# A change to a kernel

A Trainium2 kernel in raw Bass. Each change is traced through the code before it is run; then its result is given, and at the end why.

## The inputs

From the reference program:

~~~python
D_MODEL = 1024
BATCH = 1
SEQ = 1024
DEPTH = 1
DEC_BATCH = 8
DEC_SEQ = 1
PAST_LEN = 1024
PAGE_SIZE = 128
DIL_GROUPS = ((128, 1), (512, 4), (2048, 16))
N_GROUPS = len(DIL_GROUPS)
HEADS_PER_GROUP = 4
ATT_HEADS = N_GROUPS * HEADS_PER_GROUP
ATT_HEAD_DIM = 64
ATT_WIDTH = ATT_HEADS * ATT_HEAD_DIM
ATT_OUT_WIDTH = HEADS_PER_GROUP * ATT_HEAD_DIM
ALIBI_EXP = 8.0
DN_HEADS = 4
DN_HEAD_DIM = 128
DN_WIDTH = DN_HEADS * DN_HEAD_DIM
DN_CONV = 4
DN_CHUNK = 64
DT_MIN = 1e-3
DT_MAX = 1e-1
D_FF = 2816
FFN_CONV = 3
DEEPNORM_ALPHA = (2 * DEPTH) ** 0.25
DEEPNORM_BETA = (8 * DEPTH) ** -0.25
LN_EPS = 1e-5
RMS_EPS = 1e-6
OFF_DN_QKV = 3 * ATT_WIDTH
OFF_DN_Z = OFF_DN_QKV + 3 * DN_WIDTH
OFF_DN_BETA = OFF_DN_Z + DN_WIDTH
OFF_DN_A = OFF_DN_BETA + DN_HEADS
OFF_GATE = OFF_DN_A + DN_HEADS
IN_WIDTH = OFF_GATE + 2 * D_MODEL
kernel_name = 'hybrid_dilated_attn_gated_deltanet_convffn_deepnorm_step'
~~~

The reference program's inputs, by name, type and shape:

~~~text
x_prompt: float32 [1, 1024, 1024]
x_sample: float32 [8, 1, 1024]
cache_kv_w128: float32 [1, 8, 128, 2, 4, 64]
cache_kv_w512: float32 [1, 8, 512, 2, 4, 64]
cache_kv_w2048: float32 [1, 8, 1024, 2, 4, 64]
state_dn_conv: float32 [1, 8, 3, 1536]
state_dn_S: float32 [1, 8, 4, 128, 128]
state_ffn_conv: float32 [1, 8, 2, 2816]
w_in: float32 [1, 1024, 6408]
w_dn_conv: float32 [1, 4, 1536]
dn_a_log: float32 [1, 4]
dn_dt_bias: float32 [1, 4]
dn_onorm_w: float32 [1, 128]
w_att_out: float32 [1, 256, 1024]
w_dn_out: float32 [1, 512, 1024]
w_o: float32 [1, 1024, 1024]
ln1_g: float32 [1, 1024]
ln1_b: float32 [1, 1024]
w_up: float32 [1, 1024, 5632]
w_ffn_conv: float32 [1, 3, 2816]
b_ffn_conv: float32 [1, 2816]
w_down: float32 [1, 2816, 1024]
ln2_g: float32 [1, 1024]
ln2_b: float32 [1, 1024]
~~~

## The kernel

This version passes the check below. Parts that the changes do not touch are left out, as marked.

~~~python
import numpy as np
import concourse.bass as bass
from concourse import mybir
from contextlib import ExitStack
F32 = mybir.dt.float32
F32R = mybir.dt.float32r
ALU = mybir.AluOpType
ACT = mybir.ActivationFunctionType
AX = mybir.AxisListType
P = 128
D_MODEL, SEQ, SAMPLES = 1024, 1024, 8
D_FF = 2816
DIL = ((128, 1), (512, 4), (2048, 16))
GROUPS, HPG, HD = 3, 4, 64
ATT_W = GROUPS * HPG * HD
DN_H, DN_D = 4, 128
TOK = SEQ + SAMPLES
THIRDS = 3
TW = TOK // THIRDS
KT = D_MODEL // P
FT = D_FF // P
OFF_DN = 3 * ATT_W
OFF_Z = OFF_DN + 3 * DN_H * DN_D
OFF_BA = OFF_Z + DN_H * DN_D
OFF_GATE = OFF_BA + 2 * DN_H
ALPHA = 2.0 ** 0.25
LN_EPS, RMS_EPS = 1e-5, 1e-6
NEG = -1e30
N_CONSTS = 4
CONV_STEPS = 16
FFN_STEPS = 12
SMALL_0, SMALL_S, DN_STEPS = 5, 17, 18
BLOCKS = 8
TILES = SEQ // P
PAST = (128, 512, 1024)
SKEYS = (8, 8, 4)
SK = sum(SKEYS)
U_BLK = 10
U_DN = 18
U_Z = U_DN + 12
U_GATE = U_Z + DN_H
U_BRANCH = U_GATE + 16
EARLY = 4
SINGLE = 4
U_MIX = U_BRANCH + KT
U_FFN = U_MIX + KT
PIECES = (8, 8, 6)
WINDOWS = TILES + 1
LAST_USED = 3 * (U_FFN - U_BRANCH + len(PIECES) * KT)
UNITS = U_FFN + sum(2 * n + KT for n in PIECES)
U_LAST = UNITS - KT
C_ID, C_DNW, C_FFW, C_FFB, C_G1, C_B1, C_ON, C_R, C_END = np.cumsum(
    [0, P, 12 * 4, FT * 3, FT, KT, KT, 1, P]).tolist()
HB = P // 2
D_TRI, D_NEG, D_STR, D_ONE, D_LEV, D_IDH, D_END = np.cumsum([0, P, P, P, P, 6 * HB, HB]).tolist()
def third(j):
    return slice(j * TW, (j + 1) * TW)
def build(nc, I, O):
    ctx = ExitStack()
    with ctx:
        def sem(name):
            return ctx.enter_context(nc.semaphore(name))
        def held(stack, name, shape, dt=F32):
            return stack.enter_context(nc.sbuf_tensor(name, shape, dt))
        att_scr = nc.dram_tensor("att_scr", [GROUPS, SEQ, HPG * 66], F32).ap()
        dn_scr = nc.dram_tensor("dn_scr", [16, P, SEQ + P], F32).ap()
        gate_scr = nc.dram_tensor("gate_scr", [16, P, TOK], F32).ap()
        xh = held(ctx, "xh", [P, KT, TOK], F32R)
        xl = held(ctx, "xl", [P, KT, TOK], F32R)
        stage = held(ctx, "stage", [P, 2, KT * P])
        wh = held(ctx, "wh", [P, 2, KT * P], F32R)
        wl = held(ctx, "wl", [P, 2, KT * P], F32R)
        cst = held(ctx, "cst", [P, C_END])
        ident = cst[:, C_ID:C_ID + P]
        mhalf = held(ctx, "mhalf", [P, 64])
        babuf = held(ctx, "babuf", [P, 8, 9, DN_H])
        early = ExitStack()
        with early:
            qkv = held(early, "qkv", [P, 18, TOK])
            q_st = held(early, "q_st", [P, 2, P])
            k_st = held(early, "k_st", [P, 2, 2, P])
            v_st = held(early, "v_st", [P, 2, P])
            bias = held(early, "bias", [P, 4, 2, P])
            sb = held(early, "sb", [P, 4, 2, P])
            pb = held(early, "pb", [P, 4, 2, P])
            pts = held(early, "pts", [P, 8, P])
            vtok = held(early, "vtok", [P, 2, 256])
            obuf = held(early, "obuf", [P, 2, 4, 66])
            nmax = held(early, "nmax", [P, 4])
            pre = held(early, "pre", [P, 2, 3 + TOK])
            cb = held(early, "cb", [P, TOK])
            thb = held(early, "thb", [P, TOK])
            tails = held(early, "tails", [P, 12, 11])
            sconv = held(early, "sconv", [P, 12, SAMPLES, 3])
            wba = held(early, "wba", [P, KT, 8])
            bac = held(early, "bac", [P, 2, DN_H])
        xraw = qkv[:, 10:18, :]
        middle = ExitStack()
        with middle:
            oh = held(middle, "oh", [P, 6, TOK], F32R)
            ol = held(middle, "ol", [P, 6, TOK], F32R)
            with ExitStack() as part:
                gates = held(part, "gates", [P, 2, 2, TOK])
            gth = held(middle, "gth", [P, 2, TOK])
            with ExitStack() as part:
                sq = held(part, "sq", [SAMPLES, 3, 3, 256])
                qb = held(part, "qb", [P, 3, 256])
                ssc = held(part, "ssc", [P, SK, 4])
                sbias = held(part, "sbias", [P, SK, 4])
                og = held(part, "og", [P, 3, 256])
                rt = held(part, "rt", [P, SAMPLES])
                sm = held(part, "sm", [P, 16, 4])
# ... lines 113 to 123 left out
            with part:
# ... lines 125 to 128 left out
                ET = held(part, "ET", [P, 4, P])
# ... lines 130 to 138 left out
                X, Y = four(kbT[:, 0:4 * HB]), four(flat4(sq2[:, 4:8, :])[:, 0:4 * HB])
# ... lines 140 to 171 left out
        U = ctx.enter_context(nc.psum_tensor("U", [P, 3, 512], F32))
        B34 = ctx.enter_context(nc.psum_tensor("B34", [P, 2, 512], F32))
        B56 = ctx.enter_context(nc.psum_tensor("B56", [P, 2, 512], F32))
        B7 = ctx.enter_context(nc.psum_tensor("B7", [P, 512], F32))
# ... lines 176 to 232 left out
        GT = (0, 12, 6)
        ALL_QKV = 3 * U_DN
        def pairs(eng, first, count):
            with eng.Fori(0, count // 2) as i:
                for half in (0, 1):
                    yield i * 2 + (first + half), half, i
        def peeled(first, count):
            for n in range(first, first + count):
                yield n, n % 2, None
        def after(eng, s, n):
            if not (isinstance(n, int) and n <= 0):
                eng.wait_ge(s, n)
        def bulk(eng):
            yield from peeled(0, 2)
            yield from pairs(eng, 2, U_BLK - 2)
        class Steps:
            def __init__(self, eng, s):
                self.eng, self.s, self.base, self.n = eng, s, 0, 0
            def item(self, index, per):
                self.base, self.n, self.per = index * per, 0, per
            def link(self, ins):
                self.n += 1
                ins.then_inc(self.s, 1)
                self.eng.wait_ge(self.s, self.base + self.n)
# ... lines 257 to 275 left out
        def cols(tiles, g, n):
            if g == 0:
                return tiles[:, :, bass.ds(n * P, P)]
            v = tiles.rearrange("p j (i d) -> p j d i", d=DIL[g][1])
            if g == 1:
                return v[:, :, bass.ds(n[0], 1), n[1] * P:(n[1] + 1) * P].squeeze(2)
            return v[:, :, bass.ds(n * 2, 2), :]
        def packed(t, g):
            return t.rearrange("p j (d i) -> p j d i", d=2) if g == 2 else t
        def stored_before(b, par, g, n):
            if g == 0:
                return (b - par) * 8
            if g == 1:
                return n[0] * 16 + 64
            return (n - par) * 16 + 128
        LO, HI = slice(0, HB), slice(HB, P)
        def half_blocks():
            for h in range(DN_H):
                for r in (LO, HI):
                    yield h, r, slice(h * HB, (h + 1) * HB)
        QUARTERS = 18
        LEVELS = 6
        class Beside:
            def __init__(self, u, par, units, quarter, start_unit):
                self.u, self.par, self.units, self.quarter, self.start_unit, self.c = (
                    u, par, units, quarter, start_unit, 0)
            def run(self, n):
                end = min(self.c + n, QUARTERS * self.units)
                for c in range(self.c, end):
                    x, q = c // QUARTERS, c % QUARTERS
                    if q == 0:
                        self.start_unit(self.u + x, (self.par + x) % 2)
                    self.quarter(self.u + x, (self.par + x) % 2, q // 6, q % 6)
                self.c = end
            def some(self, two, one):
                self.run(two if self.units == 2 else one)
            def rest(self):
                self.run(QUARTERS * self.units)
        def tiles(eng):
            for t in range(SINGLE):
                yield t, U_GATE + EARLY + t, t % 2, 1
            for t in range(SINGLE, TILES):
                yield t, U_GATE + EARLY + SINGLE + (t - SINGLE) * 2, 0, 2
        def window(t):
            return t % 2, slice(t * P, min((t + 1) * P, TOK)), min(P, TOK - t * P)
        BESIDE_LAST = 5
        def last_slices():
            follows = {(1, 1): 0, (1, 5): 1, (2, 0): 2, (2, 3): 3, (2, 6): 4}
            for j in range(THIRDS):
                for f in range(KT):
                    yield j, f, j * KT + f, follows.get((j, f))
        def pieces():
            f0, u0, before = 0, U_FFN, 3 * (U_FFN - U_BRANCH)
            for n in PIECES:
                yield n, f0, u0, before
                f0, u0, before = f0 + n, u0 + 2 * n + KT, before + 3 * KT
        block = ctx.enter_context(nc.Block())
        @block.sync
        def _(sp):
            for i in range(4):
                sp.dma_start(xraw[:, 2 * i:2 * i + 2, :], I["xT"][:, 2 * i:2 * i + 2, :]).then_inc(x_in[i], 16)
                if i < 2:
                    sp.dma_start(stage[:, i, :], I["wu"][i]).then_inc(w_in[i], 16)
            def load(u, par):
                sp.wait_ge(w_lo, u - 1)
                sp.dma_start(stage[:, par, :], I["wu"][bass.ds(u, 1)].squeeze(0)).then_inc(w_in[par], 16)
            sp.dma_start(dn_scr[0:12, :, TOK:SEQ + P], I["wu"][0:12, :, 0:SEQ + P - TOK]).then_inc(pad_stored, 16)
            sp.dma_start(O["dnrows"], I["dnrows"][:, 1:3, :]).then_inc(shifted, 16)
            sp.dma_start(O["ffnrows"], I["ffnrows"][:, 1:2, :]).then_inc(shifted, 16)
            for u, par, _ in bulk(sp):
                load(u + 2, par)
            def next_bias(g):
                sp.wait_ge(biased, g * BLOCKS)
                sp.dma_start(bias[:], I["bias"][g]).then_inc(bias_in, 16)
                if g == 2:
                    sp.wait_ge(taken, ALL_QKV)
                    for grp in range(GROUPS):
                        keep = min(DIL[grp][0], SEQ)
                        sp.dma_start(O[f"kv{grp}"], qkv[:, GT[grp] + 2:GT[grp] + 6, SEQ - keep:TOK]).then_inc(
                            kv_stored, 16)
            def rows_out(f):
                sp.wait_ge(conv_out, f + 2)
                sp.dma_start(dn_scr[bass.ds(f, 1), :, 0:TOK].squeeze(0), thb[:]).then_inc(conv_stored, 16)
            for b, par, g, n, prev, kind in blocks_of(sp, next_bias):
                load(b + (U_BLK + 2), par)
                if kind != "att" and not (isinstance(b, int) and b == BLOCKS):
                    rows_out(b - (BLOCKS + 1))
                sp.wait_ge(o_taken, b + 1)
                src = obuf[:, par, :, :].rearrange("p h c -> p (h c)")
                if g == 0:
                    sp.dma_start(att_scr[0][bass.ds(b * P, P), :], src).then_inc(o_stored[par], 16)
                elif g == 1:
                    dst = att_scr[1].rearrange("(i d) c -> d i c", d=4)
                    sp.dma_start(dst[bass.ds(n[0], 1), par * P:(par + 1) * P, :].squeeze(0), src).then_inc(
                        o_stored[par], 16)
                else:
                    dst = att_scr[2].rearrange("(i d) c -> d i c", d=16)
                    for r in range(2):
                        sp.dma_start(dst[bass.ds(n * 2 + r, 1)].squeeze(0), src[64 * r:64 * r + 64, :]).then_inc(
                            o_stored[par], 16)
            rows_out(2 * BLOCKS - 1)
            sp.dma_start(O["dnconv"], tails[:]).then_inc(tail_stored, 16)
            sp.wait_ge(conv_stored, 16 * 16)
            sp.wait_ge(tail_stored, 16)
            for par in (0, 1):
                sp.wait_ge(o_stored[par], 16 * (4 + 4 + 8))
            sp.wait_ge(pv_done, 24)
            sp.wait_ge(conv_out, 17)
            k0 = 0
            for g in (0, 2, 1):
                src = I[f"cache{g}"].rearrange("b (c j d) e -> (b c) j d e", c=16, d=DIL[g][1])
                sp.dma_start(kvc[:, k0:k0 + SKEYS[g], 0, :], src[:, :, 0, 0:256]).then_inc(samp_in, 16)
                k0 += SKEYS[g]
            sp.wait_ge(kv_stored, 48)
            sp.wait_ge(samp_act, 1)
            sp.dma_start(sbias[:], I["sbias"]).then_inc(samp_in, 16)
            sp.dma_start(rt[:], I["rt"]).then_inc(samp_in, 16)
            load(U_GATE + 2, 0)
            k0 = 0
            for g in (0, 2, 1):
                src = I[f"cache{g}"].rearrange("b (c j d) e -> (b c) j d e", c=16, d=DIL[g][1])
                sp.dma_start(kvc[:, k0:k0 + SKEYS[g], 1, :], src[:, :, 0, 256:512]).then_inc(values_in, 16)
                k0 += SKEYS[g]
            def gate_out(u, par):
                sp.wait_ge(taken, (u + 1) * 3)
                sp.dma_start(gate_scr[bass.ds(u - U_GATE, 1)].squeeze(0), gth[:, par, :]).then_inc(gate_stored[par], 16)
            for x in range(EARLY - 1):
                load(U_GATE + 3 + x, (x + 1) % 2)
                gate_out(U_GATE + x, x % 2)
            sp.wait_ge(samp_pe, 6)
            sp.dma_start(dcst[:], I["dcst"]).then_inc(dcst_in, 16)
            def rows_in(t):
                sp.dma_start(dnin[:], dn_scr[0:12, :, bass.ds(t * P, P)].rearrange("f p t -> p f t")).then_inc(
                    dn_in, 16)
            sp.wait_ge(pad_stored, 16)
            rows_in(0)
            gate_out(U_GATE + EARLY - 1, (EARLY - 1) % 2)
            for t, u, par, units in tiles(sp):
                load(u + 2, par)
                after(sp, of_low, t)
                sp.dma_start(zin[:], dn_scr[12:16, :, bass.ds(t * P, P)].rearrange("f p t -> p f t")).then_inc(z_in, 16)
                sp.wait_ge(ao_low, t + 1)
                sp.dma_start(abuf[:].rearrange("p g h c -> p g (h c)"),
                             att_scr[:, bass.ds(t * P, P), :].rearrange("g t c -> t g c")).then_inc(att_in, 16)
                for g in range(GROUPS):
                    sp.dma_start(O[f"shift{g}"][bass.ds(t, 1)], I[f"cache{g}"][bass.ds(t, 1), 1:, :]).then_inc(
                        shifted, 16)
                sp.wait_ge(v_ready, t + 1)
                sp.dma_start(dnin[:], dn_scr[0:12, :, bass.ds((t + 1) * P, P)].rearrange("f p t -> p f t")).then_inc(
                    dn_in, 16)
                if units == 2:
                    load(u + 3, 1 - par)
                for x in range(units):
                    gate_out(u + x, (par + x) % 2)
            sp.wait_ge(s_ready, TILES + 1)
            sp.dma_start(O["pS"], S[:]).then_inc(state_stored, 16)
            sp.wait_ge(of_low, TILES)
            sp.dma_start(sin[:], dn_scr[:, :, SEQ:TOK].rearrange("f p b -> p f b")).then_inc(ds_in, 16)
            for h in range(DN_H):
                sp.dma_start(sS[:, h], I["sS"][:, h]).then_inc(state_in[h], 16)
            for par in (0, 1):
                sp.wait_ge(gate_stored[par], 16 * TILES)
            sp.wait_ge(qkn_ready, TILES + 1)
            def gates_of(f, par):
                sp.dma_start(gates[:, par, :, :], gate_scr[bass.ds(f * 2, 2)].rearrange("g p t -> p g t")).then_inc(
                    gates_in[par], 16)
            gates_of(0, 0)
            gates_of(1, 1)
            sp.wait_ge(ds_new, 8)
            sp.dma_start(O["sS"], sS[:]).then_inc(state_stored, 16)
            sp.wait_ge(of_low, TILES + 1)
            sp.wait_ge(state_stored, 32)
            sp.wait_ge(shifted, 16 * 26)
            sp.dma_start(fstate[:], I["fstate"]).then_inc(fstate_in, 16)
            def x_of(f, n):
                sp.dma_start(acc[:, bass.ds(f, n), :], I["xT"][:, bass.ds(f, n), :]).then_inc(acc_in, 16)
            for f, par, _ in pairs(sp, 0, KT - 2):
                load(f + (U_BRANCH + 2), par)
                sp.wait_ge(used, f * 3 + 3)
                gates_of(f + 2, par)
                x_of(f, 1)
            for f in range(KT - 2, KT):
                load(f + (U_BRANCH + 2), f % 2)
            x_of(KT - 2, 2)
            for u, par, _ in pairs(sp, U_MIX + 2, U_LAST - U_MIX - 2):
                load(u, par)
            for u in range(U_LAST, UNITS):
                sp.wait_ge(w_lo, u - 1)
                sp.dma_start(stage[:, u % 2, 0:PIECES[-1] * P], I["wu"][u][:, 0:PIECES[-1] * P]).then_inc(w_in[u % 2], 16)
            sp.wait_ge(f_low, FT)
            sp.wait_ge(slice_done, 3 * U_LAST)
            sp.dma_start(O["ffnconv"], ftails[:]).then_inc(ftail_stored, 16)
            sp.dma_start(g2r[:], I["g2"].to_broadcast([P, D_MODEL])).then_inc(rows2_in, 16)
            sp.dma_start(b2r[:], I["b2"].to_broadcast([P, D_MODEL])).then_inc(rows2_in, 16)
            for t in range(WINDOWS):
                par, win, m = window(t)
                sp.wait_ge(y_ready, t + 1)
                sp.wait_ge(y_rear, t + 1)
                sp.dma_start(O["y"][win, :], yt[0:m, par, :]).then_inc(y_stored[par], 16)
            sp.wait_ge(y_stored[0], 16 * 5)
            sp.wait_ge(y_stored[1], 16 * 4)
            sp.wait_ge(ftail_stored, 16)
        @block.gpsimd
        def _(pool):
            def low(u, par):
                pool.wait_ge(w_hi, u + 1)
                nc.gpsimd.tensor_tensor(wl[:, par, :], stage[:, par, :], wh[:, par, :].bitcast(F32),
                                        ALU.subtract).then_inc(w_lo, 1)
            def inverse_root(x, n):
                pool.wait_ge(ss_ready, n)
                nc.gpsimd.tensor_tensor(x, x, mhalf[0:x.shape[0], 0:x.shape[1]], ALU.pow).then_inc(rs_ready, 1)
            nc.gpsimd.memset(mhalf[:], -0.5).then_inc(half_set, 1)
            for u, par, _ in pairs(pool, 0, U_GATE):
                low(u, par)
            pool.wait_ge(half_set, 1)
            low(U_GATE, 0)
            low(U_GATE + 1, 1)
            k0, m = SK - SKEYS[1], SKEYS[1]
            pool.wait_ge(samp_in, 16 * 5)
            pool.wait_ge(samp_act, 3)
            keys = kvc[:, k0:SK, 0, :]
            nc.gpsimd.tensor_tensor(keys, keys, qb[:, 2, :].unsqueeze(1).to_broadcast([P, m, 256]), ALU.mult).then_inc(
                samp_pool, 1)
            low(U_GATE + 2, 0)
            low(U_GATE + 3, 1)
            pool.wait_ge(values_in, 16 * 3)
            pool.wait_ge(samp_act, 4)
            vals = kvc[:, k0:SK, 1, :].rearrange("p j (h e) -> p j h e", e=HD)
            nc.gpsimd.tensor_tensor(vals, vals, ssc[:, k0:SK, :].unsqueeze(3).to_broadcast([P, m, HPG, HD]),
                                    ALU.mult).then_inc(samp_pool, 1)
            low(U_GATE + EARLY, 0)
            inverse_root(rn[:, 1, :], 1)
            for t, u, par, units in tiles(pool):
                for x in range(units):
                    low(u + (x + 1), (par + x + 1) % 2)
                inverse_root(rn[:, 3, 4:8], t * 2 + 2)
                inverse_root(rn[:, 1, :], t * 2 + 3)
            inverse_root(s64[0:64, 1, 0:1], 2 * TILES + 2)
            inverse_root(s64[0:32, 1, 1:2], 2 * TILES + 3)
            def root(t, first):
                par, win, m = window(t)
                pool.wait_ge(ln_var, first + t + 1)
                nc.gpsimd.tensor_tensor(mv[0:m, par, 2:3], mv[0:m, par, 1:2], mhalf[0:m, 0:1], ALU.pow).then_inc(
                    ln_root, 1)
            for u, par, _ in pairs(pool, U_BRANCH + 1, U_FFN - U_BRANCH):
                low(u, 1 - par)
            for t in range(WINDOWS + 2):
                if t < WINDOWS:
                    root(t, 0)
                if t >= 2:
                    win = window(t - 2)[1]
                    pool.wait_ge(h_high, t - 1)
                    nc.gpsimd.tensor_tensor(hl[:, :, win], acc[:, :, win], hh[:, :, win].bitcast(F32),
                                            ALU.subtract).then_inc(h_low, 1)
            for u, par, _ in pairs(pool, U_FFN + 1, U_LAST - U_FFN):
                low(u, 1 - par)
            for u in range(U_LAST + 1, UNITS):
                pool.wait_ge(w_hi, u + 1)
                nc.gpsimd.tensor_tensor(dwl[:, u - U_LAST - 1, :], stage[:, u % 2, 0:PIECES[-1] * P],
                                        dwh[:, u - U_LAST - 1, :].bitcast(F32), ALU.subtract).then_inc(w_lo, 1)
            pool.wait_ge(rows2_in, 32)
            for t in range(WINDOWS + 1):
                if t < WINDOWS:
                    root(t, WINDOWS)
                if t >= 1:
                    par, win, m = window(t - 1)
                    pool.wait_ge(ln_mul, WINDOWS + t)
                    nc.gpsimd.tensor_tensor(yt[0:m, par, 512:], yt[0:m, par, 512:], b2r[0:m, 512:], ALU.add).then_inc(
                        y_rear, 1)
        @block.tensor
        def _(pe):
            def products(dst, par, j, ks, x=None, first=True, last=True):
                hi, lo = x or (xh, xl)
                for n, (k, xk) in enumerate(ks):
                    w = slice(k * P, (k + 1) * P)
                    for m, (a, b) in enumerate(((wh, hi), (wl, hi), (wh, lo))):
                        ins = nc.tensor.matmul(dst, a[:, par, w], b[:, xk, third(j)],
                                               start=first and n == 0 and m == 0,
                                               stop=last and n == len(ks) - 1 and m == 2)
                return ins
            def slice_start(u, par, j, n=KT):
                after(pe, taken, u * 3 + (j - 2))
                pe.wait_ge(w_lo, u + 1)
                return products(U[:, j, 0:TW], par, j, [(k, k) for k in range(n)], last=n == KT)
            def slice_rest(par, j, n):
                products(U[:, j, 0:TW], par, j, [(k, k) for k in range(n, KT)], first=False).then_inc(slice_done, 1)
            def unit_slice(u, par, j):
                slice_start(u, par, j).then_inc(slice_done, 1)
            pe.wait_ge(consts_in, 16 * N_CONSTS)
            for k in range(KT):
                pe.wait_ge(x_in[k // 2], 16)
                for j in range(THIRDS):
                    dst = (B34[0:8, 0, 0:TW], B34[0:8, 1, 0:TW], B56[0:8, 0, 0:TW])[j]
                    ins = nc.tensor.matmul(dst, wba[:, k, :], xraw[:, k, third(j)], start=k == 0, stop=k == KT - 1)
            ins.then_inc(ba_rows, 1)
            for u, par, _ in bulk(pe):
                if isinstance(u, int) and u == 0:
                    for k in range(KT):
                        pe.wait_ge(x_lo, k + 1)
# ... lines 575 to 585 left out
                parts = 2 if prev else 1
                unit_slice(u, par, 0)
                pe.wait_ge(qk_staged, b + 1)
                after(pe, biased, b)
                for h in range(HPG):
                    hp, j = h % 2, h // 2
                    rows = slice(64 * hp, 64 * hp + 64)
                    for part in range(parts):
                        ins = nc.tensor.matmul(B34[:, hp, j * 256 + part * P:j * 256 + (part + 1) * P],
                                               q_st[rows, j, :], k_st[rows, (par + part) % 2, j, :],
                                               start=True, stop=True)
                ins.then_inc(s_done, 1)
                pe.wait_ge(v_staged, b + 1)
                after(pe, v_taken, b)
                after(pe, o_taken, b)
                for j in range(2):
                    ins = nc.tensor.transpose(B7[:, j * P:(j + 1) * P], v_st[:, j, :], ident)
                ins.then_inc(v_done, 1)
                unit_slice(u, par, 1)
                slice_start(u, par, 2, 3)
                pe.wait_ge(exped, b + 1)
                after(pe, pt_taken, b)
                for slot in range(HPG):
                    for part in range(parts):
                        c = ((slot % 2) * 2 + part) * P
                        ins = nc.tensor.transpose(B56[:, slot // 2, c:c + P], pb[:, slot, part, :], ident)
                ins.then_inc(pt_done, 1)
                slice_rest(par, 2, 3)
                pe.wait_ge(pt_taken, b + 1)
                pe.wait_ge(v_taken, b + 1)
                for h in range(HPG):
                    slot = (h % 2) * 2 + h // 2
                    for part in range(parts):
                        ins = nc.tensor.matmul(B7[:, 256 + 64 * h:256 + 64 * h + 64], pts[:, 2 * slot + part, :],
                                               vtok[:, (par + part) % 2, 64 * h:64 * h + 64],
                                               start=part == 0, stop=part == parts - 1)
                ins.then_inc(pv_done, 1)
            def start_unit(u, par):
                pe.wait_ge(w_lo, u + 1)
            def quarter(u, par, j, c):
                if c == 0:
                    pe.wait_ge(taken, u * 3 + (j - 2))
                for m in range(4 * c, 4 * c + 4):
                    a, x = ((wh, xh), (wl, xh), (wh, xl))[m % 3]
                    k = m // 3
                    ins = nc.tensor.matmul(U[:, j, 0:TW], a[:, par, k * P:(k + 1) * P], x[:, k, third(j)],
                                           start=m == 0, stop=m == 3 * KT - 1)
                if c == 5:
                    ins.then_inc(slice_done, 1)
            beside = Beside(U_GATE, 0, EARLY, quarter, start_unit)
            def step(ins):
                ins.then_inc(samp_pe, 1)
            pe.wait_ge(o_taken, 24)
            pe.wait_ge(pt_taken, 24)
            pe.wait_ge(biased, 24)
            pe.wait_ge(v_taken, 24)
            for n in range(18):
                dst = (B34, B56, B7)[n // 8]
                dst = dst[0:SAMPLES, n % 8 // 4, n % 4 * P:(n % 4 + 1) * P] if n < 16 else \
                    B7[0:SAMPLES, (n - 16) * P:(n - 15) * P]
                ins = nc.tensor.matmul(dst, qkv[:, n, SEQ:TOK], ident, start=True, stop=True)
            step(ins)
            beside.run(8)
            pe.wait_ge(samp_act, 2)
            for n in range(3):
                ins = nc.tensor.matmul(B34[:, n // 2, n % 2 * 256:n % 2 * 256 + 256], cst[0:SAMPLES, C_R:C_END],
                                       sq[:, n, 0, :], start=True, stop=True)
            step(ins)
            beside.run(30)
            pe.wait_ge(samp_dve, 1)
            nc.tensor.matmul(B7[0:4, 0:P], sm[:, 0, :], ident, start=True, stop=True)
            ins = nc.tensor.matmul(B7[0:4, P:P + SAMPLES], sm[0:SAMPLES, 1, :], ident[0:SAMPLES, 0:SAMPLES],
                                   start=True, stop=True)
            step(ins)
            pe.wait_ge(samp_dve, 2)
            step(nc.tensor.matmul(B34[0:SAMPLES, 0, 0:4], sm[0:4, 4:6, :].rearrange("p a c -> p (a c)"),
                                  ident[0:4, 0:4], start=True, stop=True))
            pe.wait_ge(samp_dve, 3)
            step(nc.tensor.matmul(B56[:, 0, 0:4], cst[0:SAMPLES, C_R:C_END], sm[0:SAMPLES, 6, :],
                                  start=True, stop=True))
            beside.run(22)
            pe.wait_ge(samp_dve, 4)
            pe.wait_ge(samp_in, 16 * 5)
            for n in range(3):
                nc.tensor.matmul(B7[0:SAMPLES, 0:256], rt[:], og[:, n, :], start=n == 0, stop=False)
            for n in range(3):
                nc.tensor.matmul(B7[0:SAMPLES, 0:256], ident[0:SAMPLES, 0:SAMPLES], self_p[:, n, :], start=False,
                                 stop=n == 2)
            nc.tensor.matmul(B7[0:SAMPLES, 256:260], rt[:], sm[:, 7, :], start=True, stop=False)
            for n in range(3):
                ins = nc.tensor.matmul(B7[0:SAMPLES, 256:260], ident[0:SAMPLES, 0:SAMPLES], self_s[:, n, :],
                                       start=False, stop=n == 2)
            step(ins)
            beside.run(4)
            pe.wait_ge(samp_dve, 5)
            for n in range(2):
                ins = nc.tensor.matmul(B34[:, 1, n * SAMPLES:(n + 1) * SAMPLES], o8[:, n * P:(n + 1) * P],
                                       ident[0:SAMPLES, 0:SAMPLES], start=True, stop=True)
            step(ins)
            pe.wait_ge(ao_low, 1)
            pe.wait_ge(dcst_in, 16)
            gall = babuf[:, 1, 0:TILES, :]
            tri = dcst[:, D_TRI:D_TRI + P]
            nc.tensor.matmul(B7[:, 0:32], tri, gall, start=True, stop=True)
            nc.tensor.matmul(B7[:, 32:64], dcst[:, D_ONE:D_ONE + P], gall, start=True, stop=True).then_inc(cf_pe, 1)
            beside.rest()
            pe.wait_ge(cf_act, 3)
            def heads():
                return [(h, slice(h * P, (h + 1) * P)) for h in range(DN_H)]
            def turn_qk(t):
                pe.wait_ge(dn_in, t * 16 + 16)
                for n in range(8):
                    ins = nc.tensor.transpose(B34[:, n // 4, n % 4 * P:(n % 4 + 1) * P], dnin[:, n, :], ident)
                ins.then_inc(tr1_done, 1)
            turn_qk(0)
            for t, u, par, units in tiles(pe):
                beside = Beside(u, par, units, quarter, start_unit)
                pe.wait_ge(s_ready, t + 1)
                for h, c in heads():
                    ins = nc.tensor.transpose(B56[:, 0, c], dnin[:, 8 + h, :], ident)
                ins.then_inc(tv_done, 1)
                pe.wait_ge(g_staged, t + 1)
                for h, c in heads():
                    ins = nc.tensor.matmul(B56[:, 1, c], gB[:, h, :], tri, start=True, stop=True)
                ins.then_inc(g_done, 1)
                beside.some(3, 1)
                pe.wait_ge(qkn_ready, t + 1)
                for src, dst in ((kn, B34[:, 0, :]), (qn, B34[:, 1, :])):
                    for h, c in heads():
                        ins = nc.tensor.transpose(dst[:, c], src[:, h, :], ident)
                ins.then_inc(tr2_done, 1)
                beside.some(2, 1)
                pe.wait_ge(kbqd_ready, t + 1)
                pe.wait_ge(v_ready, t + 1)
                pe.wait_ge(of_ready, t)
                for src, dst in ((kb, B56[:, 0, :]), (qd, B7[:, :])):
                    for h, c in heads():
                        ins = nc.tensor.transpose(dst[:, c], src[:, h, :], ident)
                ins.then_inc(tr3_done, 1)
                beside.some(3, 1)
                pe.wait_ge(kqT_taken, t + 1)
                pe.wait_ge(kbqd_taken, t + 1)
                for rhs, dst in ((kbT, B34[:, 0, :]), (kqT[:, 1, :], B34[:, 1, :])):
                    for h, c in heads():
                        ins = nc.tensor.matmul(dst[:, c], kqT[:, 0, c], rhs[:, c], start=True, stop=True)
                ins.then_inc(la_done, 1)
                beside.some(4, 2)
                pe.wait_ge(xt_ready, t * (LEVELS + 1) + 1)
                for h, r, c in half_blocks():
# ... lines 735 to 810 left out
            def sample_out(n):
                h, b0 = n // 2, n % 2 * 4
                pe.wait_ge(ds_new, n + 1)
                for i in range(4):
                    col = h * SAMPLES + b0 + i
                    ins = nc.tensor.matmul(B7[:, col:col + 1], sS[:, h, b0 + i, :], s64[:, 2, col:col + 1], start=True,
                                           stop=True)
                return ins
# ... lines 819 to 840 left out
            def branch(f, par, skip_wait):
                u = f + U_BRANCH
                pe.wait_ge(w_lo, u + 1)
                for j in range(THIRDS):
                    if not skip_wait:
                        pe.wait_ge(used, f * 3 + (j - 2))
                    products(U[:, j, 0:TW], par, j, [(k, k) for k in range(2)], (oh, ol))
                    products(dbank[j][:, 0:TW], par, j, [(k, k) for k in range(2, 6)], (oh, ol)).then_inc(slice_done, 1)
# ... lines 849 to 853 left out
            def from_used(u, par, j, n, parts, ks):
                pe.wait_ge(used, n)
                pe.wait_ge(w_lo, u + 1)
                products(U[:, j, 0:TW], par, j, ks, parts).then_inc(slice_done, 1)
# ... lines 858 to 862 left out
            def by_token(t, first):
                par, win, m = window(t)
                bank = (B34, B56)[par]
                after(pe, ln_norm, first + t - 1)
                for k in range(KT):
                    ins = nc.tensor.transpose(bank[0:m, k // 4, k % 4 * P:(k % 4 + 1) * P], acc[:, k, win], ident)
                ins.then_inc(ln_in, 1)
# ... lines 870 to 920 left out
        def _(act):
# ... lines 922 to 926 left out
            def high(u, par):
                act.wait_ge(w_in[par], (u - par) * 8 + 16)
                after(act, slice_done, u * 3 - 3)
                nc.scalar.activation(wh[:, par, :], stage[:, par, :], ACT.Copy).then_inc(w_hi, 1)
            def take(u, j, dst):
                act.wait_ge(slice_done, u * 3 + (j + 1))
                nc.scalar.activation(dst, U[:, j, 0:TW], ACT.Copy).then_inc(taken, 1)
# ... lines 934 to 951 left out
                u = b + U_BLK
                parts = 2 if prev else 1
                high(u + 1, 1 - par)
                def take_part(j):
                    if kind == "att":
                        take(u, j, qkv[:, bass.ds(u, 1), third(j)].squeeze(1))
                        return
                    if j == 0:
                        act.wait_ge(conv_out, b - BLOCKS)
                    take(u, j, pre[:, par, 3 + j * TW:3 + (j + 1) * TW])
                take_part(0)
                act.wait_ge(v_done, b + 1)
                after(act, pv_done, b)
                nc.scalar.activation(vtok[:, par, :], B7[:, 0:256], ACT.Copy).then_inc(v_taken, 1)
                act.wait_ge(maxed, b + 1)
                after(act, pt_done, b)
                after(act, o_stored[par], stored_before(b, par, g, n))
                for slot in range(HPG):
                    h = (slot % 2) * 2 + slot // 2
                    ins = nc.scalar.activation(pb[:, slot, 0:parts, :], sb[:, slot, 0:parts, :], ACT.Exp,
                                               bias=nmax[:, slot:slot + 1], accum_out=obuf[:, par, h, 64:65])
                ins.then_inc(exped, 1)
                take_part(1)
                act.wait_ge(pt_done, b + 1)
                after(act, pv_done, b)
                if parts == 2:
                    src, dst = B56[:, :, :], pts[:].rearrange("p (a c) k -> p a (c k)", a=2)
                else:
                    src = B56[:].rearrange("p a (c t k) -> p a c t k", t=2, k=P)[:, :, :, 0, :]
                    dst = pts[:].rearrange("p (a c t) k -> p a c t k", a=2, t=2)[:, :, :, 0, :]
                nc.scalar.activation(dst, src, ACT.Copy).then_inc(pt_taken, 1)
                take_part(2)
                if kind != "att":
                    f = b - BLOCKS
                    after(act, conv_stored, f * 16)
                if kind == "dn":
                    act.wait_ge(conv_step, f * CONV_STEPS + CONV_STEPS)
                    nc.scalar.activation(thb[:], cb[:], ACT.Tanh, scale=0.5).then_inc(conv_tanh, 1)
                elif kind == "z":
                    act.wait_ge(taken, u * 3 + 3)
                    nc.scalar.activation(thb[:], pre[:, par, 3:3 + TOK], ACT.Tanh, scale=0.5).then_inc(conv_tanh, 1)
            def start_unit(u, par):
                high(u + 1, 1 - par)
            def quarter(u, par, j, c):
                if c == 5:
                    act.wait_ge(slice_done, u * 3 + (j + 1))
                    if j == 0:
                        after(act, gate_stored[par], (u - (U_GATE + par)) * 8)
                    nc.scalar.activation(gth[:, par, third(j)], U[:, j, 0:TW], ACT.Tanh, scale=0.5).then_inc(taken, 1)
            beside = Beside(U_GATE, 0, EARLY, quarter, start_unit)
            act.wait_ge(samp_pe, 1)
            act.wait_ge(pv_done, 24)
            for par in (0, 1):
                act.wait_ge(o_stored[par], 16 * (4 + 4 + 8))
            act.wait_ge(kv_stored, 48)
            act.wait_ge(conv_stored, 16 * 16)
            act.wait_ge(tail_stored, 16)
            act.wait_ge(conv_out, 17)
            flat = sq[:].rearrange("b g k e -> b (g k e)")
            nc.scalar.activation(flat[:, 0:1024], B34[0:SAMPLES, :, :], ACT.Copy)
            nc.scalar.activation(flat[:, 1024:2048], B56[0:SAMPLES, :, :], ACT.Copy)
            nc.scalar.activation(flat[:, 2048:2304], B7[0:SAMPLES, 0:256], ACT.Copy).then_inc(samp_act, 1)
            act.wait_ge(samp_act, 1)
            nc.scalar.activation(sq[:, :, 0, :], sq[:, :, 0, :], ACT.Copy, scale=HD ** -0.5).then_inc(samp_act, 1)
            beside.run(8)
            act.wait_ge(samp_pe, 2)
            nc.scalar.activation(qb[:, 0:2, :], B34[:, 0, :], ACT.Copy)
            nc.scalar.activation(qb[:, 2, :], B34[:, 1, 0:256], ACT.Copy).then_inc(samp_act, 1)
            beside.run(30)
            act.wait_ge(samp_pe, 5)
            act.wait_ge(samp_dve, 3)
            act.wait_ge(small_step, SMALL_S)
            nc.scalar.activation(ssc[:], ssc[:], ACT.Exp)
            nc.scalar.activation(self_s[:], self_s[:], ACT.Exp).then_inc(samp_act, 1)
            beside.run(22)
            beside.run(4)
            act.wait_ge(samp_pe, 7)
            osp = B34[:, 1, 0:2 * SAMPLES].rearrange("p (n b) -> p n b", n=2)
            nc.scalar.activation(oh[:, 0:2, SEQ:TOK], osp, ACT.Copy).then_inc(ao_high, 1)
            act.wait_ge(cf_pe, 1)
            act.wait_ge(ao_low, 1)
            nc.scalar.activation(cf[:, 1, 0:32], B7[:, 0:32], ACT.Exp)
            nc.scalar.activation(cf[:, 2, 0:32], B7[:, 32:64], ACT.Exp).then_inc(cf_act, 1)
            act.wait_ge(cf_dve, 1)
            nc.scalar.activation(cf[:, 3, 0:32], cf[:, 3, 0:32], ACT.Exp).then_inc(cf_act, 1)
            nc.scalar.activation(onh[:], cst[:, C_ON:C_ON + 1], ACT.Copy, scale=0.5).then_inc(cf_act, 1)
            def squares(t):
                act.wait_ge(tr1_done, t + 1)
                nc.scalar.activation(sq2[:].rearrange("p (a h) k -> p a (h k)", a=2), B34[:, :, :], ACT.Square,
                                     scale=0.5).then_inc(squared, 1)
            beside.rest()
            squares(0)
            for t, u, par, units in tiles(act):
                beside = Beside(u, par, units, quarter, start_unit)
                beside.some(3, 1)
                act.wait_ge(tr2_done, t + 1)
                nc.scalar.activation(kqT[:], B34[:, :, :], ACT.Copy).then_inc(kqT_taken, 1)
                beside.some(2, 1)
                act.wait_ge(tr3_done, t + 1)
                nc.scalar.activation(kbT[:], B56[:, 0, :], ACT.Copy)
                nc.scalar.activation(qdT[:], B7[:, :], ACT.Copy).then_inc(kbqd_taken, 1)
                act.wait_ge(decay_sum, t + 1)
                nc.scalar.activation(ET[:], ET[:], ACT.Exp).then_inc(decay_exp, 1)
                beside.some(3, 1)
                beside.some(4, 2)
                act.wait_ge(x_done, t + 1)
                nc.scalar.activation(X, four(B56[:, 0, 0:4 * HB]), ACT.Copy).then_inc(x_taken, 1)
                beside.some(2, 1)
                for lv in range(LEVELS):
                    act.wait_ge(y_done, t * LEVELS + (lv + 1))
                    rows = slice(0, P) if lv < LEVELS - 1 else HI
                    nc.scalar.activation(Y[rows], four(B56[rows, 1, 0:4 * HB]), ACT.Copy).then_inc(y_taken, 1)
                    beside.some(2, 1)
                    if lv == 0:
                        act.wait_ge(ae_ready, t + 1)
                        nc.scalar.activation(amx[:, 1:4, :], amx[:, 1:4, :], ACT.Exp).then_inc(ae_exp, 1)
                    if lv == 3:
                        act.wait_ge(ao_done, t + 1)
                        nc.scalar.activation(oh[:, 0:2, bass.ds(t * P, P)], B34[:, 1, 0:256].rearrange(
                            "p (n k) -> p n k", n=2), ACT.Copy).then_inc(ao_high, 1)
                act.wait_ge(xt_ready, t * (LEVELS + 1) + LEVELS)
                nc.scalar.activation(XTf[LO, :, 0:HB], XTh[LO], ACT.Copy)
                nc.scalar.activation(XTf[HI, :, HB:P], XTh[HI], ACT.Copy).then_inc(xt_diag, 1)
                act.wait_ge(wk_done, t + 1)
                nc.scalar.activation(wkT, B34[:, 0, :], ACT.Copy, scale=-1.0).then_inc(wk_taken, 1)
                beside.some(2, 1)
                act.wait_ge(u_done, t + 1)
                nc.scalar.activation(us, B34[:, 1, :], ACT.Copy).then_inc(u_taken, 1)
                beside.some(2, 1)
                act.wait_ge(od_done, t + 1)
                nc.scalar.activation(kbT[:], B56[:, 0, :], ACT.Square).then_inc(o_squared, 1)
                squares(t + 1)
                beside.rest()
                act.wait_ge(of_ready, t + 1)
                nc.scalar.activation(oh[:, 2:6, bass.ds(t * P, P)], of[:], ACT.Copy).then_inc(of_high, 1)
            nc.scalar.activation(babuf[0:SAMPLES, 6, TILES, :], babuf[0:SAMPLES, 1, TILES, :], ACT.Exp).then_inc(
                ds_act, 1)
            act.wait_ge(ds_in, 16)
            nc.scalar.activation(s64[:, 0, :], sin[:, 0:8, :].rearrange("p h b -> p (h b)"), ACT.Square,
                                 scale=0.5).then_inc(ds_act, 1)
            act.wait_ge(ds_o, 1)
            nc.scalar.activation(s64[:, 0, 0:32], B7[:, 0:32], ACT.Square).then_inc(ds_act, 1)
            act.wait_ge(of_ready, TILES + 1)
            nc.scalar.activation(oh[:, 2:6, SEQ:TOK], sof[:], ACT.Copy).then_inc(of_high, 1)
            def merge_high(f):
                for j in range(THIRDS):
                    act.wait_ge(merged, f * 3 + (j + 1))
                    nc.scalar.activation(xh[:, bass.ds(f, 1), third(j)].squeeze(1), cc[:, third(j)], ACT.Copy,
                                         scale=0.5).then_inc(m_high, 1)
# ... lines 1101 to 1105 left out
            def normed(t, first):
                par, win, m = window(t)
                act.wait_ge(ln_shift, first + t + 1)
                nc.scalar.activation(xn[par][0:m].rearrange("p (a n) -> p a n", a=2), (B34, B56)[par][0:m],
                                     ACT.Identity, bias=mv[0:m, par, 3:4], scale=mv[0:m, par, 2:3]).then_inc(ln_norm, 1)
# ... lines 1111 to 1193 left out
            def silu(b, par, kind):
                dve.wait_ge(conv_tanh, b - (BLOCKS - 1))
                src = cb[:] if kind == "dn" else pre[:, par, 3:3 + TOK]
                nc.vector.scalar_tensor_tensor(thb[:], thb[:], 1.0, src, ALU.add, ALU.mult).then_inc(conv_out, 1)
# ... lines 1198 to 1251 left out
            def mark(ins):
                ins.then_inc(samp_dve, 1)
            def wide(ap, n):
                return ap.unsqueeze(3).to_broadcast([*ap.shape, n])
# ... lines 1256 to 1328 left out
            def stage_g(t):
                nc.vector.tensor_scalar(gB, per_head(babuf[:, 1, bass.ds(t, 1), :].squeeze(1)), 1.0, None,
                                        ALU.mult).then_inc(g_staged, 1)
            def norm_sums(t, steps):
                dve.wait_ge(squared, t + 1)
                steps.link(nc.vector.tensor_reduce(rn[:, 0, :], sq2[:], AX.X, ALU.add))
                nc.vector.tensor_scalar(rn[:, 1, :], rn[:, 0, :], RMS_EPS, None, ALU.add).then_inc(ss_ready, 1)
            def normed(t, steps):
                dve.wait_ge(rs_ready, t * 2 + 1)
                nc.vector.tensor_scalar(rn[:, 2, 0:4], rn[:, 1, 0:4], 0.5 * DN_D ** -0.5, None, ALU.mult)
                steps.link(nc.vector.tensor_scalar(rn[:, 2, 4:8], rn[:, 1, 4:8], 0.5, None, ALU.mult))
                nc.vector.tensor_tensor(qn[:], q4, per_head(rn[:, 2, 0:4]), ALU.mult)
                nc.vector.tensor_tensor(kn[:], k4, per_head(rn[:, 2, 4:8]), ALU.mult).then_inc(qkn_ready, 1)
            def beta_of(t):
                return babuf[:, 0, bass.ds(t, 1), :].squeeze(1)
            def weighted(t):
                dve.wait_ge(qkn_ready, t + 1)
                nc.vector.tensor_tensor(kb[:], kn[:], per_head(beta_of(t)), ALU.mult)
                nc.vector.tensor_tensor(qd[:], qn[:], per_head(cf[:, 1, bass.ds(t * DN_H, DN_H)]), ALU.mult).then_inc(
                    kbqd_ready, 1)
# ... lines 1349 to 1457 left out
            def group_of(n):
                h, b0 = n // 2, n % 2 * 4
                col = h * SAMPLES + b0
                return sS[:, h, b0:b0 + 4, :], lambda part, base: across(s64[:, part, base + col:base + col + 4])
            def decayed(n):
                state, by = group_of(n)
                dve.wait_ge(state_in[n // 2], 16)
                st.link(nc.vector.tensor_tensor(state, state, by(3, 32), ALU.mult))
                nc.vector.tensor_tensor(sdv[:, n % 2], same(ident), by(5, 0), ALU.mult).then_inc(ds_scaled, 1)
# ... lines 1467 to 1514 left out
            def moments(t, first):
                par, win, m = window(t)
                n = first + t
                dve.wait_ge(ln_in, n + 1)
                after(dve, ln_norm, n - 1)
                for a in range(2):
                    ins = nc.vector.bn_stats(stats[0:m, par, a, :], (B34, B56)[par][0:m, a, :])
                ins.then_inc(ln_step, 1)
                dve.wait_ge(ln_step, 2 * n + 1)
                nc.vector.bn_aggr(mv[0:m, par, 0:2], stats[0:m, par].rearrange("p a s -> p (a s)")).then_inc(ln_step, 1)
                dve.wait_ge(ln_step, 2 * n + 2)
                nc.vector.tensor_scalar(mv[0:m, par, 1:2], mv[0:m, par, 1:2], LN_EPS, None, ALU.add).then_inc(ln_var, 1)
            def shift(t, first):
                par, win, m = window(t)
                dve.wait_ge(ln_root, first + t + 1)
                nc.vector.scalar_tensor_tensor(mv[0:m, par, 3:4], mv[0:m, par, 0:1], -1.0, mv[0:m, par, 2:3], ALU.mult,
                                               ALU.mult).then_inc(ln_shift, 1)
# ... lines 1532 to 1620 left out
    def put(w, k0, ks, c0):
        nonlocal n
        wu[n, :, 0:ks] = w[k0 * P:(k0 + ks) * P, c0:c0 + P].reshape(ks, P, P).transpose(1, 0, 2)
        n += 1
# ... lines 1625 to 1702 left out
OUTS = {"kv0": (P, 4, 136), "kv1": (P, 4, 520), "kv2": (P, 4, TOK), "dnconv": (P, 12, 11), "shift0": (SAMPLES, 127, 512),
# ... lines 1704 to 1721 left out
def kernel(**inputs):
    import concourse.bacc as bacc
    from concourse.bass_utils import run_bass_kernel_spmd
    nc = bacc.Bacc("TRN2", target_bir_lowering=False, num_devices=1)
    arrays = {"in_" + name: np.ascontiguousarray(a) for name, a in layout(inputs).items()}
    ins = {name[3:]: nc.dram_tensor(name, a.shape, mybir.dt.from_np(a.dtype), kind="ExternalInput").ap()
           for name, a in arrays.items()}
    outs = {name: nc.dram_tensor("out_" + name, shape, F32, kind="ExternalOutput").ap() for name, shape in OUTS.items()}
    build(nc, ins, outs)
    r = run_bass_kernel_spmd(nc, [arrays], core_ids=[0])
    r = {name: r.results[0]["out_" + name] for name in OUTS}
    return tuple(np.ascontiguousarray(a) for a in gather(r))
~~~

## The check

Each version is built for the chip and then run in the instruction-level simulator with its race detector on. The run must end, and the outputs must be finite and agree with the reference within bounds. A version can fail by a data race, a semaphore race, a deadlock, NaN or inf, wrong values, a read of memory that it has not written, or a refusal by the build. The simulator fills memory that was never written with NaN and refuses most reads of bytes that still belong to an earlier tile.

## Change 1, to the kernel above

~~~diff
--- before.py
+++ after.py
@@ -40,8 +40,8 @@
 U_Z = U_DN + 12
 U_GATE = U_Z + DN_H
 U_BRANCH = U_GATE + 16
-EARLY = 4
-SINGLE = 4
+EARLY = 6
+SINGLE = 6
 U_MIX = U_BRANCH + KT
 U_FFN = U_MIX + KT
 PIECES = (8, 8, 6)
@@ -399,17 +399,21 @@
             def gate_out(u, par):
                 sp.wait_ge(taken, (u + 1) * 3)
                 sp.dma_start(gate_scr[bass.ds(u - U_GATE, 1)].squeeze(0), gth[:, par, :]).then_inc(gate_stored[par], 16)
-            for x in range(EARLY - 1):
+            for x in range(3):
                 load(U_GATE + 3 + x, (x + 1) % 2)
                 gate_out(U_GATE + x, x % 2)
+            load(U_GATE + 6, 0)
             sp.wait_ge(samp_pe, 6)
             sp.dma_start(dcst[:], I["dcst"]).then_inc(dcst_in, 16)
+            gate_out(U_GATE + 3, 1)
+            load(U_GATE + 7, 1)
             def rows_in(t):
                 sp.dma_start(dnin[:], dn_scr[0:12, :, bass.ds(t * P, P)].rearrange("f p t -> p f t")).then_inc(
                     dn_in, 16)
             sp.wait_ge(pad_stored, 16)
             rows_in(0)
-            gate_out(U_GATE + EARLY - 1, (EARLY - 1) % 2)
+            gate_out(U_GATE + 4, 0)
+            gate_out(U_GATE + 5, 1)
             for t, u, par, units in tiles(sp):
                 load(u + 2, par)
                 after(sp, of_low, t)
@@ -503,7 +507,8 @@
             vals = kvc[:, k0:SK, 1, :].rearrange("p j (h e) -> p j h e", e=HD)
             nc.gpsimd.tensor_tensor(vals, vals, ssc[:, k0:SK, :].unsqueeze(3).to_broadcast([P, m, HPG, HD]),
                                     ALU.mult).then_inc(samp_pool, 1)
-            low(U_GATE + EARLY, 0)
+            for u in range(U_GATE + 4, U_GATE + EARLY + 1):
+                low(u, u % 2)
             inverse_root(rn[:, 1, :], 1)
             for t, u, par, units in tiles(pool):
                 for x in range(units):
@@ -651,19 +656,21 @@
                 ins = nc.tensor.matmul(B34[:, n // 2, n % 2 * 256:n % 2 * 256 + 256], cst[0:SAMPLES, C_R:C_END],
                                        sq[:, n, 0, :], start=True, stop=True)
             step(ins)
-            beside.run(30)
+            beside.run(36)
             pe.wait_ge(samp_dve, 1)
             nc.tensor.matmul(B7[0:4, 0:P], sm[:, 0, :], ident, start=True, stop=True)
             ins = nc.tensor.matmul(B7[0:4, P:P + SAMPLES], sm[0:SAMPLES, 1, :], ident[0:SAMPLES, 0:SAMPLES],
                                    start=True, stop=True)
             step(ins)
+            beside.run(1)
             pe.wait_ge(samp_dve, 2)
             step(nc.tensor.matmul(B34[0:SAMPLES, 0, 0:4], sm[0:4, 4:6, :].rearrange("p a c -> p (a c)"),
                                   ident[0:4, 0:4], start=True, stop=True))
+            beside.run(1)
             pe.wait_ge(samp_dve, 3)
             step(nc.tensor.matmul(B56[:, 0, 0:4], cst[0:SAMPLES, C_R:C_END], sm[0:SAMPLES, 6, :],
                                   start=True, stop=True))
-            beside.run(22)
+            beside.run(30)
             pe.wait_ge(samp_dve, 4)
             pe.wait_ge(samp_in, 16 * 5)
             for n in range(3):
@@ -1017,13 +1024,13 @@
             act.wait_ge(samp_pe, 2)
             nc.scalar.activation(qb[:, 0:2, :], B34[:, 0, :], ACT.Copy)
             nc.scalar.activation(qb[:, 2, :], B34[:, 1, 0:256], ACT.Copy).then_inc(samp_act, 1)
-            beside.run(30)
+            beside.run(38)
             act.wait_ge(samp_pe, 5)
             act.wait_ge(samp_dve, 3)
             act.wait_ge(small_step, SMALL_S)
             nc.scalar.activation(ssc[:], ssc[:], ACT.Exp)
             nc.scalar.activation(self_s[:], self_s[:], ACT.Exp).then_inc(samp_act, 1)
-            beside.run(22)
+            beside.run(30)
             beside.run(4)
             act.wait_ge(samp_pe, 7)
             osp = B34[:, 1, 0:2 * SAMPLES].rearrange("p (n b) -> p n b", n=2)
~~~

### Trace

1. Hunks in order.
 - `EARLY = 6`, `SINGLE = 6`: alters `tiles()` and `Beside(U_GATE, 0, EARLY, ...)`; touches U banks 0-2, gth, wh/wl/stage.
 - SP: `range(3)`; new `load(U_GATE + 6, 0)` before the samp_pe wait; `gate_out(U_GATE + 3, 1)` and `load(U_GATE + 7, 1)` after the dcst DMA; `gate_out` of +4 and +5 after `rows_in(0)`.
 - Pool: `low` of +4 to +6 in place of +4.
 - PE: run(36), run(1), run(1), run(30) in place of run(30), run(22).
 - ACT: run(38), run(30) in place of run(30), run(22).

2. Constants. U_DN=18, U_Z=30, U_GATE=34, U_BRANCH=50. The early units are now 34..39. `tiles()` gives t=0..5 units 40..45 with par t%2, then t=6: 34+6+6=46, par 0, two units; t=7: 48, par 0, two units. The sum is 6+6+4=16, so gates end at 49. Parities equal u%2 everywhere.

3. Is every unit loaded once, to the right half? The block loop ends at b=23 with `load(b + (U_BLK + 2), par)` = 35. Then come 36 (par 0); 37, 38, 39 (par 1, 0, 1); 40 (par 0); 41 (par 1). Tile t=0 loads 42, t=5 loads 47 in half 1, t=6 loads 48 and 49, t=7 loads 50 and 51. The branch loop starts with f=0 loading 52. The sequence has neither gap nor repeat.

4. Is every unit split once? ACT `high`: the block loop reaches 34; the early Beside starts units 34..39, giving high(35)..high(40); tiles give 41..50. Pool `low`: 34, 35, 36, 37, then 38, 39, 40; tile t=0 does 41, t=6 does 47 and 48, t=7 does 49 and 50; the branch loop starts at `U_BRANCH + 1` = 51. The w_lo count equals u+1 throughout.

5. Do the Beside cursors of PE and ACT agree? PE: 8, 44, 45, 46, 76, 80, rest 108. ACT: 8, 46, 76, 80, rest 108. They meet at 46. Could ACT wait on a quarter that PE issues only after ACT's next signal? At ACT cursor 46, quarters 0..45 are consumed; the last c==5 is quarter 41 (unit 36, j=0), with `slice_done` ≥109. PE issues quarter 41 inside run(36), which needs only samp_act 2 before it, given by ACT before any run. This does not block.

6. Does PE get through run(36)? At quarter 36 it waits `w_lo` ≥37, which is low(36). Pool reaches that after samp_in 80, samp_act 3 and the keys product. samp_act 3 comes before ACT's run(38), once samp_pe 2 is given; PE gives that before run(36). high(36) sits at ACT quarter 18, load 36 is issued after samp_act 1. ACT quarter 36 does high(37): load 37 needs w_lo ≥36, low(35), done by Pool before keys; slice_done ≥108 is PE quarter 35. Unit 36 j=0 on ACT needs `gate_stored[0]` ≥16, from gate_out(34), issued after load 37 with taken ≥105. All earlier.

7. The single quarters: 44 and 45 are unit 36, j=1, c=2 and 3, in the middle of an accumulation in U bank 1. Matmuls between them write B7, then B34. The Trainium skill's PSUM page has `start` clear bits only over its own bank and the written quadrants, so U's partial sum survives. Neither quarter has c==0 or c==5, so no wait or increment is added between samp_dve waits.

8. Run(30), quarters 46..75, is the first to enter unit 38 ahead of samp_dve 4. Can that close a cycle? At quarter 72 PE waits w_lo ≥39, low(38), which Pool does after `values_in` 48, samp_act 4 and vals. samp_act 4 follows samp_pe 5 and samp_dve 3, and PE's step 5 precedes run(30). Low(38) needs high(38), ACT quarter 54, with load 38 (w_lo ≥37) queued after gate_out(34). Low(37) before vals needs high(37), ACT quarter 36, before samp_act 4; that is exactly inside run(38). Quarter 72 also waits taken ≥112, ACT quarter 59. ACT quarter 72 does high(39): load 39 needs w_lo ≥38 and follows gate_out(35), taken ≥108. The vals product precedes low(38) on Pool, so samp_pool 2 is given before PE stalls. The DVE lines for samp_dve 4 are left out; the Pool and ACT signals ahead of it are not delayed behind it.

9. ACT run(4), quarters 76..79: quarter 77 is unit 38 j=0, needing slice_done ≥115 from PE after samp_dve 4 and step 6, and `gate_stored[0]` ≥ (38-34)*8 = 32, from gate_out(36). SP issues that with taken ≥111 (ACT quarter 53), ahead of load 40 and samp_pe 6. ACT's samp_act 4 is already given, so PE is not waiting on ACT here.

10. SP's moved lines: load 40 waits w_lo ≥39, low(38), not dependent on samp_pe 6. After samp_pe 6 and dcst, gate_out(37) waits taken ≥114, ACT quarter 71. Load 41 waits w_lo ≥40, low(39), whose high is at quarter 72. So rows_in(0) is reached without PE's turn_qk(0). Does anything before it need dn_in? PE's `beside.rest()` waits only dcst_in and cf signals ahead of it. Unit 39 on ACT needs gate_stored[1] ≥32, from gate_out(37), before rows_in. ACT's high(40) at quarter 90 needs load 40 and slice_done ≥117. Pool's low(40) stalls until then, and the next Pool item, inverse_root, needs squares(0), which ACT issues after rest. No cycle.

11. Races on gth: unit 38 rewrites half 0 after gate_stored[0] ≥32; unit 40 (tile 0) waits (40-34)*8=48, from gate_out(38), issued before the SP tile loop; unit 41 waits 48 on half 1, from gate_out(39). Two DMAs on one gate_stored never overlap: gate_out(38) waits taken 117, and ACT passed ≥32 before producing it. The final wait of 16*TILES per half counts eight each: right.
 stage reuse: load(u) waits low(u-2), and on Pool that follows high(u-2), so both readers are over and w_in cannot mix two loads. wh reuse: high(u) waits slice_done 3u-3, past unit u-2; low(u-2) is ordered through w_in of load u. wl(u) is written after w_hi u+1, itself after slice_done.

12. Do dcst and rows_in lose an order? Before dcst the same values remain: taken ≥111 through gate_out(36), samp_pe 6; before rows_in the waits only grow. No wait was removed.

13. Two-unit tiles at t=6: SP load 48 needs low(46) (Pool, t=5); load 49 needs low(47); unit 46 needs gate 44 (count 80 on half 0, from t=4), unit 47 needs gate 45 from t=5. high(48) at cursor 18 waits slice_done 141, end of unit 46. At t=7 unit 48 needs gate_out(46), issued at the end of SP's t=6 with taken ≥141. t=4 and t=5 become single tiles with matching `some` arguments on both engines; PE's and ACT's rest close unit 44 and 45. Any DVE use of `tiles` is left out, but its t and the sum of tiles are unchanged.

14. Weighing. No fault is found. The riskiest new access is PE's entry into unit 38 before samp_dve 4; it is closed by Pool's vals product standing before `low(u, u % 2)` and by samp_act 4 standing ahead of ACT's run(30). The forecast is a pass, with the remaining doubt in the unprinted DVE part.

Verdict before the run: it passes the check (chance of passing: 90 in 100).

### Result

The version passed the check. It also gave the right result on a Trainium2 chip.

## Why change 1 passed

A near version deadlocked:

~~~text
DeadlockException: Deadlock detected!
simulate(): machine quiescent with 57 timeline(s) still parked — deadlock:
  core 0 I-12145: parked on SemWait { wait: SyncWait { sync_type: semaphore, id: 203, ant_name: Some("cf_act"), wait_mode: sem_ge_imm, wait_value: Some(1), wait_reg: None }, receive_overhead_ns: 7 }
  core 0 I-3266: parked on SemWait { wait: SyncWait { sync_type: semaphore, id: 147, ant_name: Some("dcst_in"), wait_mode: sem_ge_imm, wait_value: Some(16), wait_reg: None }, receive_overhead_ns: 29 }
[cut]
~~~

From that version to this one:

~~~diff
--- before.py
+++ after.py
@@ -400,9 +400,12 @@
                 sp.wait_ge(taken, (u + 1) * 3)
                 sp.dma_start(gate_scr[bass.ds(u - U_GATE, 1)].squeeze(0), gth[:, par, :]).then_inc(gate_stored[par], 16)
-            for x in range(EARLY - 1):
+            for x in range(3):
                 load(U_GATE + 3 + x, (x + 1) % 2)
                 gate_out(U_GATE + x, x % 2)
+            load(U_GATE + 6, 0)
             sp.wait_ge(samp_pe, 6)
             sp.dma_start(dcst[:], I["dcst"]).then_inc(dcst_in, 16)
+            gate_out(U_GATE + 3, 1)
+            load(U_GATE + 7, 1)
             def rows_in(t):
                 sp.dma_start(dnin[:], dn_scr[0:12, :, bass.ds(t * P, P)].rearrange("f p t -> p f t")).then_inc(
@@ -410,5 +413,6 @@
             sp.wait_ge(pad_stored, 16)
             rows_in(0)
-            gate_out(U_GATE + EARLY - 1, (EARLY - 1) % 2)
+            gate_out(U_GATE + 4, 0)
+            gate_out(U_GATE + 5, 1)
             for t, u, par, units in tiles(sp):
                 load(u + 2, par)
~~~

Six early units put the risk on the sync queue. Before `beside.rest()` the tensor and scalar queues stop at quarter 80, inside unit 38. The tensor queue then needs `pe.wait_ge(dcst_in, 16)`. Quarters 83 and 89, the last two slices of unit 38, come only afterwards.

The near version kept `for x in range(EARLY - 1)`, which with EARLY = 6 issues `gate_out` for units 34 to 38 ahead of the dcst DMA. The one for unit 38 waits `taken` ≥ 117, which the scalar queue reaches at quarter 89. So sync waits for unit 38, unit 38 waits for dcst, and dcst stands behind sync's wait. The message names the `dcst_in` ≥ 16 park. The `cf_act` park is likely a consequence, since `cf_act` follows `cf_pe`, which follows that wait. Sync's own park is in the cut part, so that leg comes from the code.

In the passing version `for x in range(3)` ends at unit 36, `taken` ≥ 111, quarter 53. The added `load(U_GATE + 6, 0)` needs `w_lo` ≥ 39, whose `high(38)` is at quarter 54. After the DMA, `gate_out(U_GATE + 3, 1)` needs quarter 71, and units 38 and 39 are stored after `rows_in(0)`. The rule is from the code: nothing ahead of the dcst DMA may need a quarter of 80 or later.

The trace in hindsight. Steps 9, 10 and 12 decide it: the highest `taken` wait before dcst is 111, and quarter 80 is reached without dcst. Step 14 names unit 38's entry as riskiest; the near run points to the gate stores before dcst.
False: step 13, "count 80 on half 0": (46-34)*8 = 96, six stores. Step 12, "the same values remain": load 40 adds `w_lo` ≥ 39 where the earlier bound was 38. Step 8, "given before PE stalls": PE may already be parked on `w_lo` ≥ 39; the product only precedes its release. Step 10, "waits only dcst_in and cf signals ahead of it": ahead of `beside.rest()` the tensor queue also waits `samp_dve` ≥ 5 and `ao_low` ≥ 1, and its `cf_act` wait comes after it; the cf waits ahead of rest are the scalar queue's. Step 7, "Matmuls between them write B7, then B34": the B7 matmuls precede quarter 44, only the B34 one lies between quarters 44 and 45, and the B56 one follows; none touches U, so the conclusion holds.
Steps 8 and 13 left the vector-engine lines unseen; the passing result settles that doubt for this version.

To carry over. When a count such as EARLY also bounds a loop of waiting stores on a DMA queue, compare the last `taken` value demanded before a later DMA with the work the engines finish before they wait for that DMA.
